# Order of the attention steps on the tensor engine: value products moved ahead of the next pair's scores, with the waits that go with them

A Trainium2 kernel in raw Bass, reviewed for correctness before it was run.

## The reference

~~~python
import jax, jax.numpy as jnp
from jax import lax
import numpy as np
D_MODEL = 1024
BATCH = 1
SEQ = 256
DEPTH = 1
N_HEADS = 8
HEAD_DIM = 64
ATTN_WIDTH = N_HEADS * HEAD_DIM
CONV_WIDTH = D_MODEL // 2
CONV_KERNEL = 31
MOBA_BLOCK = 256
MOBA_TOPK = 3
Q_CHUNK = 64
D_FF = 4 * D_MODEL
EPS = 1e-6
IN_COLS = 3 * ATTN_WIDTH + 2 * CONV_WIDTH + 2 * D_MODEL
kernel_name = "hybrid_moba_conformer_conv_block"
def rmsnorm(x, g):
    xf = x.astype(jnp.float32)
    y = xf * lax.rsqrt(jnp.mean(xf * xf, axis=-1, keepdims=True) + EPS)
    return (y * g.astype(jnp.float32)).astype(x.dtype)
def layernorm(x, g, b):
    xf = x.astype(jnp.float32)
    mu = jnp.mean(xf, axis=-1, keepdims=True)
    var = jnp.mean(jnp.square(xf - mu), axis=-1, keepdims=True)
    y = (xf - mu) * lax.rsqrt(var + EPS)
    return (y * g.astype(jnp.float32) + b.astype(jnp.float32)).astype(x.dtype)
def gather_blocks(blocks, idx):
    return jax.vmap(jax.vmap(lambda bl, ix: bl[ix]))(blocks, idx)
def moba_attention(q, k, v):
    b, h, s, dh = q.shape
    nb = -(-s // MOBA_BLOCK)
    s_pad = nb * MOBA_BLOCK
    pad = [(0, 0), (0, 0), (0, s_pad - s), (0, 0)]
    kb = jnp.pad(k, pad).reshape(b, h, nb, MOBA_BLOCK, dh)
    vb = jnp.pad(v, pad).reshape(b, h, nb, MOBA_BLOCK, dh)
    scale = dh ** -0.5
    k_mean = jnp.mean(kb.astype(jnp.float32), axis=3)
    gate = jnp.einsum('bhsd,bhnd->bhsn', q.astype(jnp.float32), k_mean)
    q_blk = jnp.arange(s) // MOBA_BLOCK
    past = jnp.arange(nb)[None, :] < q_blk[:, None]
    gate = jnp.where(past, gate, -jnp.inf)
    k_sel = max(1, min(MOBA_TOPK, nb - 1))
    top_val, top_idx = lax.top_k(gate, k_sel)
    sel_valid = jnp.isfinite(top_val)
    pos_in_block = jnp.arange(MOBA_BLOCK)
    n_chunks = s // Q_CHUNK
    def chunk(i):
        s0 = i * Q_CHUNK
        qc = lax.dynamic_slice_in_dim(q, s0, Q_CHUNK, axis=2)
        idx = lax.dynamic_slice_in_dim(top_idx, s0, Q_CHUNK, axis=2)
        ok = lax.dynamic_slice_in_dim(sel_valid, s0, Q_CHUNK, axis=2)
        k_g = gather_blocks(kb, idx)
        v_g = gather_blocks(vb, idx)
        own = s0 // MOBA_BLOCK
        k_own = lax.dynamic_index_in_dim(kb, own, axis=2, keepdims=False)
        v_own = lax.dynamic_index_in_dim(vb, own, axis=2, keepdims=False)
        l_sel = jnp.einsum('bhcd,bhckld->bhckl', qc, k_g).astype(jnp.float32) * scale
        l_sel = jnp.where(ok[..., None], l_sel, -jnp.inf)
        l_own = jnp.einsum('bhcd,bhld->bhcl', qc, k_own).astype(jnp.float32) * scale
        qpos = s0 + jnp.arange(Q_CHUNK)
        causal = (own * MOBA_BLOCK + pos_in_block)[None, :] <= qpos[:, None]
        l_own = jnp.where(causal, l_own, -jnp.inf)
        logits = jnp.concatenate([l_sel.reshape(b, h, Q_CHUNK, k_sel * MOBA_BLOCK), l_own], axis=-1)
        p = jax.nn.softmax(logits, axis=-1)
        p_sel = p[..., :k_sel * MOBA_BLOCK].reshape(b, h, Q_CHUNK, k_sel, MOBA_BLOCK)
        p_own = p[..., k_sel * MOBA_BLOCK:]
        o = (jnp.einsum('bhckl,bhckld->bhcd', p_sel, v_g.astype(jnp.float32))
             + jnp.einsum('bhcl,bhld->bhcd', p_own, v_own.astype(jnp.float32)))
        return o.astype(q.dtype)
    out = lax.map(chunk, jnp.arange(n_chunks))
    return out.transpose(1, 2, 0, 3, 4).reshape(b, h, s, dh)
def conformer_conv(u, w_dw, b_dw, ln_g, ln_b):
    a, g = jnp.split(u, 2, axis=-1)
    z = a * jax.nn.sigmoid(g)
    z = lax.conv_general_dilated(
        z, w_dw[:, None, :].astype(z.dtype), window_strides=(1,),
        padding=[(CONV_KERNEL - 1, 0)],
        dimension_numbers=('NWC', 'WIO', 'NWC'),
        feature_group_count=CONV_WIDTH) + b_dw
    z = layernorm(z, ln_g, ln_b)
    return jax.nn.silu(z)
def setup_inputs(seed: int = 0) -> dict:
    key = jax.random.key(seed)
    ks = jax.random.split(key, 20)
    n = jax.random.normal
    f = jnp.float32
    return {
        "x": n(ks[0], (BATCH, SEQ, D_MODEL), f),
        "g_mix": 1.0 + 0.02 * n(ks[1], (DEPTH, D_MODEL), f),
        "w_in": n(ks[2], (DEPTH, D_MODEL, IN_COLS), f) * D_MODEL ** -0.5,
        "b_glu": 0.02 * n(ks[3], (DEPTH, 2 * CONV_WIDTH), f),
        "w_dw": n(ks[4], (DEPTH, CONV_KERNEL, CONV_WIDTH), f) * CONV_KERNEL ** -0.5,
        "b_dw": 0.02 * n(ks[5], (DEPTH, CONV_WIDTH), f),
        "ln_g": 1.0 + 0.02 * n(ks[6], (DEPTH, CONV_WIDTH), f),
        "ln_b": 0.02 * n(ks[7], (DEPTH, CONV_WIDTH), f),
        "w_conv_pw": n(ks[8], (DEPTH, CONV_WIDTH, D_MODEL), f) * CONV_WIDTH ** -0.5,
        "b_conv_pw": 0.02 * n(ks[9], (DEPTH, D_MODEL), f),
        "w_attn_up": n(ks[10], (DEPTH, ATTN_WIDTH, D_MODEL), f) * ATTN_WIDTH ** -0.5,
        "w_out": n(ks[11], (DEPTH, D_MODEL, D_MODEL), f) * D_MODEL ** -0.5,
        "g_ffn": 1.0 + 0.02 * n(ks[12], (DEPTH, D_MODEL), f),
        "w_ff1": n(ks[13], (DEPTH, D_MODEL, D_FF), f) * D_MODEL ** -0.5,
        "w_ff2": n(ks[14], (DEPTH, D_FF, D_MODEL), f) * D_FF ** -0.5,
        "g_final": 1.0 + 0.02 * n(ks[15], (D_MODEL,), f),
    }
def reference(x, g_mix, w_in, b_glu, w_dw, b_dw, ln_g, ln_b, w_conv_pw, b_conv_pw,
              w_attn_up, w_out, g_ffn, w_ff1, w_ff2, g_final):
    b, s, _ = x.shape
    c_q = ATTN_WIDTH
    c_k = 2 * ATTN_WIDTH
    c_v = 3 * ATTN_WIDTH
    c_u = c_v + 2 * CONV_WIDTH
    c_ga = c_u + D_MODEL
    for l in range(DEPTH):
        h = rmsnorm(x, g_mix[l])
        proj = h @ w_in[l]
        q = proj[..., :c_q].reshape(b, s, N_HEADS, HEAD_DIM).transpose(0, 2, 1, 3)
        k = proj[..., c_q:c_k].reshape(b, s, N_HEADS, HEAD_DIM).transpose(0, 2, 1, 3)
        v = proj[..., c_k:c_v].reshape(b, s, N_HEADS, HEAD_DIM).transpose(0, 2, 1, 3)
        u = proj[..., c_v:c_u] + b_glu[l]
        gate_a = jax.nn.sigmoid(proj[..., c_u:c_ga])
        gate_c = jax.nn.sigmoid(proj[..., c_ga:])
        o = moba_attention(q, k, v).transpose(0, 2, 1, 3).reshape(b, s, ATTN_WIDTH)
        branch_a = o @ w_attn_up[l]
        cz = conformer_conv(u, w_dw[l], b_dw[l], ln_g[l], ln_b[l])
        branch_c = cz @ w_conv_pw[l] + b_conv_pw[l]
        merged = gate_a * branch_a + gate_c * branch_c
        x = x + merged @ w_out[l]
        h = rmsnorm(x, g_ffn[l])
        x = x + jnp.square(jax.nn.relu(h @ w_ff1[l])) @ w_ff2[l]
    return rmsnorm(x, g_final)
_drawn_inputs = setup_inputs
def setup_inputs(seed=0):
    import zlib
    import numpy as np
    out = dict(_drawn_inputs(seed))
    spreads = {}
    factors = {'g_mix': 6.01,
     'b_glu': 8.0,
     'b_dw': 12.966,
     'ln_g': 26.14,
     'ln_b': 26.5,
     'b_conv_pw': 18.977,
     'g_ffn': 8.832,
     'g_final': 8.102}
    for name, (base, spread) in spreads.items():
        noise = np.random.default_rng([zlib.crc32(name.encode()), seed]).standard_normal(out[name].shape)
        drawn = base * np.exp(spread * noise) if base else spread * noise
        out[name] = __import__('jax').numpy.asarray(drawn.astype(out[name].dtype))
    for name, factor in factors.items():
        out[name] = (out[name] * factor).astype(out[name].dtype)
    return out
~~~

## The kernel before

This version passed the check below.

Parts that the change does not touch are left out, as marked.

~~~python
from contextlib import ExitStack
import concourse.bass as bass
from concourse import mybir
P = 128
T = 256
TT = T // P
D = 1024
KD = D // P
HEADS, HD = 8, 64
A = HEADS * HD
C = D // 2
CC = C // P
TAPS = 31
F = 4 * D
W = 512
HK = 4
EPS = 1e-6
SCALE = HD ** -0.5
MASKED = -1e30
SLOTS = 4
WARM = 9
WARM_AGAIN = 5
AHEAD = 3
AHEAD_LOOP = 2
ORDER = [3, 4, 0, 1, 2, 5, 6, 7, 8]
UG, Q, K, V, GA, GC = 1, 2, 3, 4, 5, 7
U_ATTN = 2 * len(ORDER)
U_CONV = U_ATTN + 2
U_OUT = U_CONV + 2
U_FF = U_OUT + 4
FB = F // W
U_LOOP = U_FF + 2
U_LAST = U_LOOP + 4 * (FB - 1)
UNITS = U_LAST + 2
assert U_LOOP % SLOTS == 0
S_VEC = 1
GLU_AT = {2: 0, 4: 1}
S_QT, S_KT = 6, 8
S_ATT = 9
PAIRS = HEADS // 2
S_OLO = S_ATT + 6
S_GATE = 14
S_LN = 16
S_SILU = U_ATTN
CONV = [(tap, c) for tap in range(1, 10) for c in (0, 1)]
CONV += [(tap, c) for tap in range(1, 10) for c in (2, 3)]
CONV += [(tap, c) for tap in range(10, TAPS) for c in range(4)]
CONV_AT = {2: 6, 3: 12, 4: 9, 5: 9, 6: 9, 7: 9, 8: 9, 9: 6, 10: 8, 11: 8, 12: 8, 13: 12, 14: 10, 15: 5}
assert len(CONV) == sum(CONV_AT.values()) == (TAPS - 1) * 4
F32 = mybir.dt.float32
F32R = mybir.dt.float32r
BF16 = mybir.dt.bfloat16
ALU = mybir.AluOpType
ACT = mybir.ActivationFunctionType
AX = mybir.AxisListType
V_BGLU, V_BDW, V_LNG, V_LNB, V_GFFN = 0, 8, 12, 16, 20
VROWS = 28
# ... lines 58 to 60 left out
def conv_before(m):
    tap, c = CONV[m]
    return CONV.index((tap - 1, c)) if tap > 1 else None
def build(nc, x, g_mix, w_in, b_glu, w_dw, b_dw, ln_g, ln_b, w_conv_pw, b_conv_pw,
          w_attn_up, w_out, g_ffn, w_ff1, w_ff2, g_final, out):
# ... lines 66 to 73 left out
    def unit_source(n):
# ... lines 75 to 78 left out
        if n < U_OUT:
            v = wattn_v if n < U_CONV else wconv_v
            col = (n - U_ATTN) % 2
            return v[:, :, col * W:col * W + W]
# ... lines 83 to 90 left out
    with ExitStack() as ctx:
        def sb(name, shape, dt=F32):
            return ctx.enter_context(nc.sbuf_tensor(name, shape, dt))
        def sem(name):
            return ctx.enter_context(nc.semaphore(name))
# ... lines 96 to 110 left out
        PAD = TAPS - 1
# ... lines 112 to 129 left out
        ln_var = sb("ln_var", [P, TT])
        smax = sb("smax", [P, PAIRS, 4])
        nbias = sb("nbias", [P, PAIRS, 4])
        psums = sb("psums", [P, PAIRS, 4])
        rinv = sb("rinv", [P, PAIRS, 4])
        gmix_rows = o_t[0:KD, 2, 0:P]
        vec_rows = o_t[0:VROWS, 0, 0:P]
# ... lines 137 to 141 left out
        ps = ctx.enter_context(nc.psum_tensor("ps", [P, 8, W], F32))
# ... lines 143 to 176 left out
        const_made = sem("const_made")
        ident_made = sem("ident_made")
        vec_tr = sem("vec_tr")
        vec_made = sem("vec_made")
# ... lines 181 to 185 left out
        rstd_made = sem("rstd_made")
        evac = sem("evac")
        gate_made = sem("gate_made")
        glu_tr = sem("glu_tr")
# ... lines 190 to 202 left out
        qk_tr = sem("qk_tr")
        qk_made = sem("qk_made")
        mask_made = sem("mask_made")
        scored = sem("scored")
# ... lines 207 to 214 left out
        norm_made = sem("norm_made")
        ot_made = sem("ot_made")
        o_hi = sem("o_hi")
        o_lo = sem("o_lo")
# ... lines 219 to 248 left out
        def _(sp):
# ... lines 250 to 274 left out
            with sp.Fori(0, FB - 1) as i:
                for j in range(4):
                    if j < 2:
                        source = wff1_v[:, HK * j:HK * j + HK, bass.ds(i * W + W, W)]
                    else:
                        source = wff2_v[bass.ds(i, 1), :, :, (j - 2) * W:(j - 1) * W].rearrange("f p c n -> p (f c) n")
                    sp.wait_ge(lo_made, i * 4 + (U_LOOP + j - SLOTS + 1))
# ... lines 282 to 289 left out
        def _(pool):
            nc.gpsimd.memset(ident[:], 0.0).then_inc(const_made, 1)
            pool.wait_ge(const_made, 1)
            nc.gpsimd.affine_select(out=ident[:], in_=ident[:], compare_op=ALU.not_equal, fill=1.0, base=0,
                                    pattern=[[-1, P]], channel_multiplier=1).then_inc(ident_made, 1)
            nc.gpsimd.memset(mask[:], 0.0).then_inc(const_made, 1)
            nc.gpsimd.memset(half_neg[:], -0.5).then_inc(const_made, 1)
            nc.gpsimd.memset(z[:, :, 0:PAD], 0.0).then_inc(const_made, 1)
            pool.wait_ge(const_made, 2)
            nc.gpsimd.affine_select(out=mask[:], in_=mask[:], compare_op=ALU.is_ge, fill=MASKED, base=0,
                                    pattern=[[0, TT], [-1, P]], channel_multiplier=1).then_inc(mask_made, 1)
            pool.wait_ge(ident_made, 1)
            pool.wait_ge(const_made, 3)
            def inverse_root(k, source, count):
# ... lines 304 to 311 left out
        def _(act):
            act.dma_start(gmix_rows, g_mix.rearrange("l (c p) -> (l c) p", p=P)).then_inc(gmix_full, 16)
            def high(n):
                act.wait_ge(raw_full[n % SLOTS], raw_count(n))
                if n >= SLOTS:
                    act.wait_ge(used, n - SLOTS + 1)
                part = slice(0, HK) if n > 3 else slice(2, HK)
                nc.scalar.copy(w_hi[:, n % SLOTS, part], raw[:, n % SLOTS, part]).then_inc(hi_made, 1)
            act.wait_ge(zero_made, 1)
# ... lines 321 to 351 left out
            def take(b):
# ... lines 353 to 362 left out
                elif b == V:
                    dst, fn = v_nat[:], ACT.Copy
                else:
                    g, col = divmod(b - GA, 2)
                    dst, fn = gates[:, g, :, col * W:col * W + W], ACT.Sigmoid
                for t in range(TT):
                    last = nc.scalar.activation(dst[:, t], ps[:, bank + t], fn, scale=rstd[:, 0, t:t + 1])
                last.then_inc(evac, 1)
            def qk_out(i, bank):
                act.wait_ge(qk_tr, i + 1)
                nc.scalar.copy(qk_t[:, i], chunks(bank)).then_inc(qk_made, 1)
            def exps(p):
                act.wait_ge(nbias_made, p + 1)
# ... lines 376 to 393 left out
            def o_out(p):
                act.wait_ge(pv_done, p + 1)
                nc.scalar.copy(o_t[:, p], o_pair()).then_inc(ot_made, 1)
            def probs_out(p):
                act.wait_ge(p_tr, p + 1)
# ... lines 399 to 406 left out
            for n in range(U_LOOP):
# ... lines 408 to 436 left out
                if n < U_ATTN and n % 2 == 1 and 0 < n // 2 < GA:
                    take(n // 2)
                if S_ATT + 2 <= n < S_ATT + 2 + PAIRS:
                    o_out(n - S_ATT - 2)
                if S_ATT + 1 <= n <= S_ATT + PAIRS:
                    probs_out(n - S_ATT - 1)
                if S_ATT <= n < S_ATT + PAIRS:
                    exps(n - S_ATT)
                    normalise(n - S_ATT)
                if n == S_ATT + PAIRS - 1:
                    take(GA)
                if n < U_ATTN and n % 2 == 1 and n // 2 > GA:
                    take(n // 2)
                if n == S_GATE:
                    act.wait_ge(evac, GA + 1)
                    part = gates[:, 0, :, 0:W]
                    nc.scalar.activation(part, part, ACT.Sigmoid).then_inc(gate_made, 1)
                if n == S_OLO:
                    act.wait_ge(ot_made, PAIRS)
                    nc.scalar.copy(b_hi[:, 0:CC], o_t[:]).then_inc(o_hi, 1)
                if n == S_SILU:
# ... lines 458 to 470 left out
                if n in (U_OUT + 3, U_FF):
                    half = 0 if n == U_OUT + 3 else 1
                    act.wait_ge(h_tr, half + 1)
                    for c in range(4):
# ... lines 475 to 481 left out
            def cross_out(blocks, units):
                for half in range(2):
                    if half == 0:
                        act.wait_ge(ff1_half, blocks)
                    else:
                        act.wait_ge(used, units)
                    nc.scalar.copy(hid[:, 2 * half:2 * half + 2],
# ... lines 489 to 519 left out
        def _(dve):
# ... lines 521 to 562 left out
            def conv_products(step):
                for m in conv_share(step):
                    tap, c = CONV[m]
                    if tap == 1:
                        dve.wait_ge(conv_first, c + 1)
                    else:
                        dve.wait_ge(conv_step, conv_before(m) + 1)
                    w = tap * CC + c
# ... lines 571 to 588 left out
            def tile_products(n, t):
                if t == 0:
                    dve.wait_ge(tile_done, n - U_CONV + 1)
                else:
                    dve.wait_ge(used, n + 1)
            for n in range(U_LOOP):
                if n in GLU_AT:
# ... lines 596 to 602 left out
                    dve.wait_ge(const_made, 4)
                if S_ATT <= n < S_ATT + PAIRS:
                    row_max(n - S_ATT)
                if n == S_LN:
                    dve.wait_ge(conv_tr, 1)
# ... lines 608 to 635 left out
                if n in (U_ATTN, U_ATTN + 1):
                    col = n - U_ATTN
                    dve.wait_ge(used, n + 1)
                    dve.wait_ge(evac, len(ORDER))
                    dve.wait_ge(gate_made, 1)
                    for t in range(TT):
                        nc.vector.tensor_tensor(nat[:, t, col * W:col * W + W], ps[:, 2 * (1 - col) + t],
                                                gates[:, 0, t, col * W:col * W + W], ALU.mult).then_inc(m_attn, 1)
                if n in (U_CONV + 1, U_OUT):
                    col, bank = n - U_CONV - 1, (TB, SB0)[n - U_CONV - 1]
                    for t in range(TT):
                        dve.wait_ge(m_hi, 2 * col + t + 1)
                        tok = slice(t * P, t * P + P)
                        nc.vector.tensor_tensor(a_lo[:, 4 * col:4 * col + 4, tok], tile_chunks(bank, t),
                                                a_hi[:, 4 * col:4 * col + 4, tok].bitcast(F32),
                                                ALU.subtract).then_inc(m_lo, 1)
                if n in (U_CONV, U_CONV + 1):
                    col = n - U_CONV
                    dve.wait_ge(m_attn, 2 * col + 2)
                    for t in range(TT):
                        tile_products(n, t)
                        g = gates[:, 1, t, col * W:col * W + W]
                        nc.vector.tensor_tensor(g, ps[:, 2 * (1 - col) + t], g, ALU.mult).then_inc(m_conv, 1)
                        dve.wait_ge(m_conv, 2 * col + t + 1)
                        part = nat[:, t, col * W:col * W + W]
                        nc.vector.tensor_tensor(part, part, gates[:, 1, t, col * W:col * W + W], ALU.add).then_inc(merged, 1)
                if n in (U_OUT + 3, U_FF):
                    half = 0 if n == U_OUT + 3 else 1
                    for c in range(4):
                        k = 4 * half + c
                        dve.wait_ge(h_hi, k // 2 * 2 + 2)
                        nc.vector.scalar_tensor_tensor(out=b_lo[:, k], in0=chunks(2 - 2 * half)[:, c],
                                                       scalar=vec[:, V_GFFN + k:V_GFFN + k + 1],
                                                       in1=b_hi[:, k].bitcast(F32), op0=ALU.mult,
                                                       op1=ALU.subtract).then_inc(h_lo, 1)
                if n in (U_OUT + 2, U_OUT + 3):
                    col = n - U_OUT - 2
                    for t in range(TT):
                        tile_products(n, t)
                        part = res[:, t, col * W:col * W + W]
                        nc.vector.tensor_tensor(part, ps[:, 2 * (1 - col) + t], part, ALU.add).then_inc(res2, 1)
                if n == U_FF:
                    dve.wait_ge(sq_made, 2 * TT)
                    nc.vector.tensor_scalar(ms[:, 1], sq_sum[:, 1, 0:TT], 1.0 / D, EPS, ALU.mult, ALU.add).then_inc(ms_made, 1)
                    dve.wait_ge(ms_made, 3)
                    nc.vector.reciprocal(rsq[:], ms[:, 1]).then_inc(rsq_made, 1)
                if n == S_OLO:
                    conv_products(n)
                if n and n + AHEAD < U_LOOP + AHEAD_LOOP:
                    low(n + AHEAD)
                if S_ATT <= n < S_ATT + PAIRS:
                    inverse(n - S_ATT)
                if n != S_OLO:
                    conv_products(n)
                if n == S_OLO:
                    dve.wait_ge(o_hi, 1)
                    nc.vector.tensor_tensor(b_lo[:, 0:CC], o_t[:], b_hi[:, 0:CC].bitcast(F32),
                                            ALU.subtract).then_inc(o_lo, 1)
            def hidden_sum(crosses):
                for half in range(2):
                    pair = slice(2 * half, 2 * half + 2)
                    dve.wait_ge(cross_made, crosses + (half + 1))
                    nc.vector.tensor_tensor(hid[:, pair], ps[:, TB + 2 * half:TB + 2 * half + 2, 0:T], hid[:, pair],
                                            ALU.add).then_inc(sum_made, 1)
            def hidden_square(blocks):
                dve.wait_ge(sum_made, blocks * 2)
                nc.vector.scalar_tensor_tensor(out=hid_sq, in0=hid, scalar=0.0, in1=hid, op0=ALU.max,
                                               op1=ALU.mult).then_inc(square_made, 1)
            def hidden_low(hi, lo, blocks):
                dve.wait_ge(f_hi, blocks)
                nc.vector.tensor_tensor(lo[:, 0:4], hid_sq, hi[:, 0:4].bitcast(F32), ALU.subtract).then_inc(f_lo, 1)
            hidden_sum(0)
            hidden_square(1)
            with dve.Fori(0, FB - 1) as i:
                for j in range(4):
                    slot = (j + AHEAD_LOOP) % SLOTS
                    dve.wait_ge(hi_made, i * 4 + (U_LOOP + j + AHEAD_LOOP + 1))
                    nc.vector.tensor_tensor(w_lo[:, slot], raw[:, slot], w_hi[:, slot].bitcast(F32),
                                            ALU.subtract).then_inc(lo_made, 1)
                    if j == 0:
                        hidden_low(a_hi, a_lo, i + 1)
                    if j == 1:
                        hidden_sum(i * 2 + 2)
                        dve.wait_ge(f_lo, i + 1)
                        hidden_square(i + 2)
            hidden_low(b_hi, b_lo, FB)
            dve.wait_ge(rsq_made, 1)
            dve.wait_ge(bc_full, 16)
            for t in range(TT):
                for col in range(2):
                    part = slice(col * W, col * W + W)
                    dve.wait_ge(ff_done, 2 * t + col + 1)
                    nc.vector.scalar_tensor_tensor(out=res[:, t, part], in0=ps[:, 2 * t + col], scalar=rsq[:, t:t + 1],
                                                   in1=res[:, t, part], op0=ALU.mult, op1=ALU.add).then_inc(y_made, 1)
                    dve.wait_ge(y_made, 2 * t + col + 1)
                    nc.vector.tensor_tensor(gates[:, 0, t, part], res[:, t, part], gfin_bc[:, part],
                                            ALU.mult).then_inc(y_scaled, 1)
                    dve.wait_ge(sq_made, 2 * TT + 2 * t + col + 1)
                    if col == 0:
                        nc.vector.tensor_scalar(sq_sum[:, 1, 2 + t:3 + t], sq_sum[:, 2, 2 * t:2 * t + 1], 1.0 / D, EPS,
                                                ALU.mult, ALU.add).then_inc(mean_part, 1)
                dve.wait_ge(mean_part, t + 1)
                nc.vector.scalar_tensor_tensor(out=ms[:, 2, t:t + 1], in0=sq_sum[:, 2, 2 * t + 1:2 * t + 2], scalar=1.0 / D,
                                               in1=sq_sum[:, 1, 2 + t:3 + t], op0=ALU.mult, op1=ALU.add).then_inc(ms_made, 1)
                dve.wait_ge(rstd_made, 3 + t)
                nc.vector.tensor_scalar(res[:, t, 0:W], gates[:, 0, t, 0:W], rstd[:, 3 + t, 0:1], None,
                                        ALU.mult).then_inc(out_made, 1)
        @block.tensor
        def _(pe):
            def transpose(dst, src):
                return nc.tensor.transpose(dst, src, ident[0:src.shape[0], 0:src.shape[0]])
            def transpose_chunks(bank, source):
                for c in range(4):
                    for t in range(TT):
                        last = transpose(chunks(bank)[:, c, t * P:t * P + P], source(t, c))
                return last
            def products(slot, k, hi, lo, bank, t, start, stop, seeded=False):
                dst = ps[:, bank]
                tok = slice(t * P, t * P + P)
                nc.tensor.matmul(dst, lo[:, tok], w_hi[:, slot, k], start=start, stop=False, skip_group_check=seeded)
                nc.tensor.matmul(dst, hi[:, tok], w_hi[:, slot, k], start=False, stop=False, skip_group_check=seeded)
                return nc.tensor.matmul(dst, hi[:, tok], w_lo[:, slot, k], start=False, stop=stop, skip_group_check=seeded)
            def weights(n):
                pe.wait_ge(hi_made, n + 1)
                pe.wait_ge(lo_made, n + 1)
            def unit(n, hi, lo, first, bank, start, stop, between=None, place=HK - 1, tiles=False,
                     seeded=False):
                weights(n)
                for t in range(TT):
                    for k in range(HK):
                        last = products(n % SLOTS, k, hi[:, first + k], lo[:, first + k], bank(t), t,
                                        start and k == 0, stop and k == HK - 1, seeded)
                        if tiles and t == 0 and k == HK - 1:
                            last.then_inc(tile_done, 1)
                        if t == 0 and k == place and between is not None:
                            between()
                last.then_inc(used, 1)
            pe.wait_ge(zero_made, 1)
            for _ in range(WARM):
                nc.tensor.matmul(ps[:, 0], zero_b[:, 0:P], zero_b[:], start=True, stop=True)
            pe.wait_ge(ident_made, 1)
            pe.wait_ge(gmix_full, 16)
            transpose(ps[:, SB0, 0:KD], gmix_rows).then_inc(gmix_tr, 1)
            for t in range(TT):
                pe.wait_ge(x_full[t], 16)
                for k in range(KD):
                    last = transpose(x_chunk(k)[:, t * P:t * P + P], res[:, t, k * P:k * P + P])
                    if t == TT - 1 and k % 2 == 1:
                        last.then_inc(x_tr, 1)
            for _ in range(WARM_AGAIN):
                nc.tensor.matmul(ps[:, 0], zero_b[:, 0:P], zero_b[:], start=True, stop=True)
            def high_products(n, k):
                for t in range(TT):
                    tok = slice(t * P, t * P + P)
                    nc.tensor.matmul(ps[:, t], a_lo[:, HK * n + k, tok], w_hi[:, n, k], start=n == 0 and k == 0, stop=False)
                    nc.tensor.matmul(ps[:, t], a_hi[:, HK * n + k, tok], w_hi[:, n, k], start=False, stop=False)
            def low_products(n, k):
                for t in range(TT):
                    tok = slice(t * P, t * P + P)
                    last = nc.tensor.matmul(ps[:, t], a_hi[:, HK * n + k, tok], w_lo[:, n, k], start=False,
                                            stop=n == 1 and k == HK - 1)
                return last
            for k in (0, 1):
                pe.wait_ge(xt_lo, k + 1)
                pe.wait_ge(first_hi[k], 1)
                high_products(0, k)
            pe.wait_ge(first_lo, 1)
            for k in (0, 1):
                low_products(0, k)
            pe.wait_ge(xt_lo, 4)
            pe.wait_ge(hi_made, 1)
            for k in (2, 3):
                high_products(0, k)
            pe.wait_ge(lo_made, 1)
            for k in (2, 3):
                last = low_products(0, k)
            last.then_inc(used, 1)
            pe.wait_ge(xt_lo, 6)
            pe.wait_ge(second_hi, 1)
            for k in (0, 1):
                high_products(1, k)
            pe.wait_ge(second_lo, 1)
            for k in (0, 1):
                low_products(1, k)
            pe.wait_ge(xt_lo, KD)
            pe.wait_ge(hi_made, 2)
            for k in (2, 3):
                high_products(1, k)
            pe.wait_ge(lo_made, 2)
            for k in (2, 3):
                last = low_products(1, k)
            last.then_inc(used, 1)
            def scores(p):
                for s, at, keys in ((1, 0, 256), (0, 256, 128)):
                    for h in range(2):
                        rows = slice(HD * h, HD * h + HD)
                        last = nc.tensor.matmul(ps[:, SB0 + h, at:at + keys], qk_t[rows, 0, p, s * P:s * P + P],
                                                qk_t[rows, 1, p, 0:keys], start=True, stop=True)
                last.then_inc(scored, 1)
            def probs_transposed(p):
                pe.wait_ge(norm_made, p + 1)
                if p:
                    pe.wait_ge(pt_made, p)
                if p > 1:
                    pe.wait_ge(ot_made, p - 1)
                for h in range(2):
                    for blk, at in enumerate((512 + P * h, 256 * h, 256 * h + P)):
                        o = (3 * h + blk) * P
                        last = transpose(ps[:, TB + o // W, o % W:o % W + P], probs[:, at:at + P])
                last.then_inc(p_tr, 1)
            def values(p):
                pe.wait_ge(pt_made, p + 1)
                if p:
                    pe.wait_ge(ot_made, p)
                for kb in range(2):
                    for h in range(2):
                        head = slice(HD * (2 * p + h), HD * (2 * p + h) + HD)
                        at = 3 * h * P + 2 * P * kb
                        last = nc.tensor.matmul(o_pair()[HD * h:HD * h + HD, kb * P:T], v_nat[:, kb, head],
                                                probs_t[:, at:at + T - kb * P], start=kb == 0, stop=kb == 1)
                last.then_inc(pv_done, 1)
            def glu_transposed(hb):
                pe.wait_ge(vec_made, 2)
                pe.wait_ge(evac, hb + 1)
                for c in (2 * hb, 2 * hb + 1):
                    for part in range(2):
                        for t in range(TT):
                            col = hb * W + part * (W // 2) + c % 2 * P
                            last = transpose(ps[:, TB + c, part * T + t * P:part * T + t * P + P], nat[:, t, col:col + P])
                    last.then_inc(glu_tr, 1)
            for n in range(1, U_ATTN):
                b, half = divmod(n, 2)
                if half == 0 and b >= 2:
                    pe.wait_ge(evac, b - 1)
                if n == 2:
                    pe.wait_ge(third_lo, 1)
                if n == 3:
                    pe.wait_ge(fourth_lo, 1)
                if n > 1:
                    unit(n, a_hi, a_lo, HK * half, lambda t: 2 * (b % 2) + t, half == 0, half == 1,
                         (lambda: glu_transposed(GLU_AT[n])) if n in GLU_AT else None)
                if n == S_VEC:
                    pe.wait_ge(vec_full, 16 * 6)
                    transpose(ps[:, SB0 + 1, 0:VROWS], vec_rows)
                    transpose(ps[:, SB0 + 1, P:P + TAPS * CC], dw_rows).then_inc(vec_tr, 1)
                if n == S_QT:
                    pe.wait_ge(evac, Q + 1)
                    pe.wait_ge(z_made, CC)
                    transpose_chunks(TB, lambda t, c: nat[:, t, c * P:c * P + P]).then_inc(qk_tr, 1)
                if n == S_KT:
                    pe.wait_ge(evac, K + 1)
                    transpose_chunks(SB0, lambda t, c: nat[:, t, W + c * P:W + c * P + P]).then_inc(qk_tr, 1)
                if S_ATT <= n < S_ATT + PAIRS:
                    if n == S_ATT:
                        pe.wait_ge(qk_made, 2)
                    else:
                        pe.wait_ge(exp_made, n - S_ATT)
                    scores(n - S_ATT)
                if S_ATT + 1 <= n <= S_ATT + PAIRS:
                    probs_transposed(n - S_ATT - 1)
                if S_ATT + 2 <= n < S_ATT + 2 + PAIRS:
                    if n == S_ATT + 2:
                        pe.wait_ge(evac, V + 1)
                    values(n - S_ATT - 2)
                if n == S_LN:
                    pe.wait_ge(conv_step, (TAPS - 1) * CC)
                    pe.wait_ge(ot_made, PAIRS)
                    for t in range(TT):
                        for c in range(CC):
                            last = transpose(ps[:, TB + t, c * P:c * P + P], conv[:, c, t * P:t * P + P])
                    last.then_inc(conv_tr, 1)
            def zn_transposed():
                pe.wait_ge(zn_made, 1 + TT)
                transpose_chunks(SB0, lambda t, c: zn[:, t, c * P:c * P + P]).then_inc(zn_tr, 1)
            def merged_transposed(col, bank):
                for t in range(TT):
                    pe.wait_ge(merged, 2 * col + t + 1)
                    for c in range(4):
                        last = transpose(tile_chunks(bank, t)[:, c], nat[:, t, col * W + c * P:col * W + c * P + P])
                    last.then_inc(m_tr, 1)
            def res_transposed(col):
                pe.wait_ge(res2, 2 * col + 2)
                transpose_chunks(2 - 2 * col, lambda t, c: res[:, t, col * W + c * P:col * W + c * P + P]).then_inc(h_tr, 1)
            for col in range(2):
                pe.wait_ge(o_lo, 1)
                pe.wait_ge(evac, len(ORDER) - 1 + col)
                unit(U_ATTN + col, b_hi, b_lo, 0, lambda t: 2 * (1 - col) + t, True, True,
                     zn_transposed if U_ATTN + col == S_SILU else None)
            for col in range(2):
                pe.wait_ge(bias_set, 2 * col + 2)
                pe.wait_ge(cz_lo, 2)
                unit(U_CONV + col, b_hi, b_lo, CC, lambda t: 2 * (1 - col) + t, False, True,
                     (lambda: merged_transposed(0, TB)) if col == 1 else None, tiles=True, seeded=True)
            for half in range(2):
                for col in range(2):
                    if half == 0:
                        pe.wait_ge(m_lo, 2)
                        pe.wait_ge(merged, 2 * col + 2)
                    else:
                        pe.wait_ge(m_lo, 4)
                    unit(U_OUT + 2 * half + col, a_hi, a_lo, HK * half, lambda t: 2 * (1 - col) + t, half == 0, half == 1,
                         ((lambda: merged_transposed(1, SB0)) if half == 0 and col == 0 else
                          (lambda: res_transposed(0)) if half == 1 and col == 1 else None),
                         place=1 if half == 1 else HK - 1, tiles=True)
            def up(slot, j, between=None, place=0, sums=None):
                for c in range(4):
                    cols = slice(c * P, c * P + P)
                    if sums is not None and c % 2 == 0:
                        pe.wait_ge(sum_made, sums + (c // 2 + 1))
                    for k in range(HK):
                        kk = HK * j + k
                        nc.tensor.matmul(ps[:, TB + c], w_hi[:, slot, k, cols], b_both[:, kk].rearrange("p a t -> p (a t)"),
                                         start=kk == 0, stop=False)
                        last = nc.tensor.matmul(ps[:, TB + c, 0:T], w_lo[:, slot, k, cols], b_hi[:, kk],
                                                start=False, stop=kk == KD - 1)
                    if j == 1 and c == 1:
                        last.then_inc(ff1_half, 1)
                    if c == place and between is not None:
                        between()
                last.then_inc(used, 1)
            for half in range(2):
                pe.wait_ge(h_lo, 4 * half + 4)
                weights(U_FF + half)
                up((U_FF + half) % SLOTS, half, (lambda: res_transposed(1)) if half == 0 else None)
            def hidden_block(i, first):
                for j in range(4):
                    pe.wait_ge(hi_made, i * 4 + (U_LOOP + j + 1))
                    pe.wait_ge(lo_made, i * 4 + (U_LOOP + j + 1))
                    if j < 2:
                        up(j, j, sums=i * 2 if j == 0 else None)
                        continue
                    if j == 2:
                        pe.wait_ge(f_lo, i + 1)
                    for t in range(TT):
                        for k in range(HK):
                            last = products(j, k, a_hi[:, k], a_lo[:, k], 2 * t + j - 2, t, first and k == 0, False)
                    last.then_inc(used, 1)
            hidden_block(0, True)
            with pe.Fori(1, FB - 1) as i:
                hidden_block(i, False)
            weights(U_LAST + 1)
            pe.wait_ge(f_lo, FB)
            for t in range(TT):
                for col in range(2):
                    for k in range(HK):
                        last = products(col, k, b_hi[:, k], b_lo[:, k], 2 * t + col, t, False, k == HK - 1)
                    last.then_inc(ff_done, 1)
_INS = ['x', 'g_mix', 'w_in', 'b_glu', 'w_dw', 'b_dw', 'ln_g', 'ln_b', 'w_conv_pw', 'b_conv_pw',
        'w_attn_up', 'w_out', 'g_ffn', 'w_ff1', 'w_ff2', 'g_final']
_OUTS = [((1, 256, 1024), 'float32')]
def kernel(**inputs):
    import numpy as _np
    import concourse.bacc as _bacc
    from concourse import mybir as _mybir
    from concourse.bass_utils import run_bass_kernel_spmd as _run
    nc = _bacc.Bacc("TRN2", target_bir_lowering=False, num_devices=1)
    arrays, args = {}, []
    for name in _INS:
        a = _np.ascontiguousarray(inputs[name])
        arrays[f"in_{name}_dram"] = a
        args.append(nc.dram_tensor(f"in_{name}_dram", a.shape, _mybir.dt.from_np(a.dtype), kind="ExternalInput").ap())
    for i, (shape, dtype) in enumerate(_OUTS):
        dt = _mybir.dt.from_np(_np.dtype(dtype))
        args.append(nc.dram_tensor(f"out_{i}_dram", shape, dt, kind="ExternalOutput").ap())
    build(nc, *args)
    r = _run(nc, [arrays], core_ids=[0])
    got = tuple(r.results[0][f"out_{i}_dram"] for i in range(len(_OUTS)))
    return got[0]
~~~

## The change

The change issues the value products of an earlier head pair before the scores of the next pair, for the steps where both are due. The tensor engine then has ready work while the exponentials of the previous pair are still running, and the attention output of a pair is evacuated earlier. The last two pairs keep their old place after the probability transposes. The waits on `ot_made`, `evac`, `qk_made` and `ident_made` are set to match the new order.

~~~diff
--- before.py
+++ after.py
@@ -835,10 +835,10 @@
             def probs_transposed(p):
                 pe.wait_ge(norm_made, p + 1)
                 if p:
                     pe.wait_ge(pt_made, p)
-                if p > 1:
-                    pe.wait_ge(ot_made, p - 1)
+                if p:
+                    pe.wait_ge(ot_made, min(p, PAIRS - 2))
                 for h in range(2):
                     for blk, at in enumerate((512 + P * h, 256 * h, 256 * h + P)):
                         o = (3 * h + blk) * P
                         last = transpose(ps[:, TB + o // W, o % W:o % W + P], probs[:, at:at + P])
@@ -884,19 +884,22 @@
                     transpose_chunks(TB, lambda t, c: nat[:, t, c * P:c * P + P]).then_inc(qk_tr, 1)
                 if n == S_KT:
                     pe.wait_ge(evac, K + 1)
                     transpose_chunks(SB0, lambda t, c: nat[:, t, W + c * P:W + c * P + P]).then_inc(qk_tr, 1)
+                if n == S_ATT + 2:
+                    pe.wait_ge(evac, V + 1)
+                if n == S_ATT:
+                    pe.wait_ge(qk_made, 2)
+                    pe.wait_ge(ident_made, 3)
+                if S_ATT + 2 <= n < S_ATT + PAIRS:
+                    values(n - S_ATT - 2)
                 if S_ATT <= n < S_ATT + PAIRS:
-                    if n == S_ATT:
-                        pe.wait_ge(qk_made, 2)
-                    else:
+                    if n > S_ATT:
                         pe.wait_ge(exp_made, n - S_ATT)
                     scores(n - S_ATT)
                 if S_ATT + 1 <= n <= S_ATT + PAIRS:
                     probs_transposed(n - S_ATT - 1)
-                if S_ATT + 2 <= n < S_ATT + 2 + PAIRS:
-                    if n == S_ATT + 2:
-                        pe.wait_ge(evac, V + 1)
+                if S_ATT + PAIRS <= n < S_ATT + 2 + PAIRS:
                     values(n - S_ATT - 2)
                 if n == S_LN:
                     pe.wait_ge(conv_step, (TAPS - 1) * CC)
                     pe.wait_ge(ot_made, PAIRS)
~~~

## The check

The check is the build for the chip, then a run in the instruction-level simulator with its race detector on. The run must end, and the outputs must be finite and agree with the reference within bounds. The ways it can end:

A. it passes
B. a data race: two accesses to the same memory (SBUF, PSUM or DRAM) that nothing orders, a PSUM bank conflict among them
C. a semaphore race: a wait that different increments can meet, or an increment or clear that is not ordered with a wait and can change what the wait sees
D. deadlock or hang: instructions wait on each other for ever, whether the build finds the cycle, the simulator stops, or the run times out
E. NaN or inf turns up in an output or on the way
F. wrong values: finite, but they differ from the reference by more than the check allows
G. a read of memory that was never written or still holds another tile's data, or an access out of bounds
H. the build refuses the kernel: no space, an operand or instruction that the hardware rules do not allow, or a check of the builder such as low-precision accumulation
I. the chip stops the program with an error

## The review, before the run

**New order on the tensor engine.** With S_ATT = 9 and PAIRS = 4:
- n=9: scores(0).
- n=10: scores(1), probs_transposed(0).
- n=11: values(0), scores(2), probs_transposed(1).
- n=12: values(1), scores(3), probs_transposed(2).
- n=13: probs_transposed(3), values(2).
- n=14: values(3).

Each pair still gets each step exactly once. The conditions `S_ATT + 2 <= n < S_ATT + PAIRS` (11, 12) and `S_ATT + PAIRS <= n < S_ATT + 2 + PAIRS` (13, 14) do not overlap.

**`ot_made` in `probs_transposed`.** The wait is now `min(p, PAIRS - 2)`, which gives 1, 2, 2 for p = 1, 2, 3.
- Before probs_transposed(1), values(0) has been issued, and ACT's o_out(0) at n=11 needs only `pv_done` 1. It runs before ACT's probs_out(1), so there is no cycle.
- For p=2, o_out(1) at n=12 follows values(1). This is safe.
- For p=3, values(2) comes after the transpose, so 3 would deadlock and 2 is correct. It also covers every value product issued by then, so no unread o_pair result is in PSUM when the transposes write.

**`probs_t` reuse.** `values(p)` waits for `pt_made` p + 1. ACT calls `o_out(n - S_ATT - 2)`, which waits for `pv_done`, ahead of `probs_out(n - S_ATT - 1)`. The buffer is therefore not overwritten under a value product. Safe.

**o_pair reuse.** `values(p)` still waits for `ot_made` p. Safe.

**Scores banks.** `scores(n - S_ATT)` keeps `exp_made` at n - S_ATT for n > 9, so the wait on the bank's reader is unchanged.

**`evac` at n=11.** The wait for V + 1 = 4 now stands before values(0). ACT's take(3) runs at its n=7, and take(GA) only at n=12, so 4 is reached without anything from step 11. Safe.

**`ident_made` at n=9.** This place deserves the least trust. The new line is `pe.wait_ge(ident_made, 3)`.
- The only increment shown is Pool's `affine_select(out=ident[:], ...).then_inc(ident_made, 1)`. It stands in no loop, so the semaphore ends at 1.
- The other constants go elsewhere: the four memsets signal `const_made`, and the mask's `affine_select` signals `mask_made`.
- The other two waits on the semaphore, `pool.wait_ge(ident_made, 1)` and the tensor engine's own before the first transpose, both ask for 1. They fit a total of one.
- The tensor-engine block is shown in full and adds no increment. A rescue would have to sit in the omitted lines of the sync engine, Pool, ACT or DVE, under a semaphore that names one finished object. Nothing in the attention step needs a third event of that name.

With a total of 1, the tensor engine finishes unit 9 and then sits at that wait for ever. scores(0) is never issued, so `scored` stays at 0. DVE's row_max(0) then has nothing to read, `nbias_made` stays short, and ACT stops in exps(0). The weight stream stops too. No other engine can release the tensor engine, so the run cannot end.

**Shapes, layouts, numerics.** No operand, slice or start/stop flag changes. The arithmetic is the same in another order of issue, so a wrong value or a NaN has no source here. Pool's identity was already ordered by the earlier wait for 1, so no read of unwritten memory is added.

**Chances.** A 4%, B 2%, C 1%, D 91%, E 0%, F 1%, G 0%, H 1%, I 0%.

Forecast: D

## The result

The version deadlocked.

~~~text
DeadlockException: Deadlock detected!
simulate(): machine quiescent with 32 timeline(s) still parked — deadlock:
  core 0 I-1478: parked on DeviceAcquire { device: Engine { engine: PE, component: WAIT_STAGE }, role: OTHER, parts: DeviceParts { mask: 65535, mode: 0 } }
  core 0 I-1478: parked on SemWait { wait: SyncWait { sync_type: semaphore, id: 130, ant_name: Some("ident_made"), wait_mode: sem_ge_imm, wait_value: Some(3), wait_reg: None }, receive_overhead_ns: 29 }
  core 0 I-1479: parked on DeviceAcquire { device: Engine { engine: PE, component: WAIT_STAGE }, role: OTHER, parts: DeviceParts { mask: 65535, mode: 0 } }
  core 0 I-1480: parked on DeviceAcquire { device: Engine { engine: PE, component: WAIT_STAGE }, role: OTHER, parts: DeviceParts { mask: 65535, mode: 0 } }
  core 0 I-1481: parked on DeviceAcquire { device: Engine { engine: PE, component: WAIT_STAGE }, role: OTHER, parts: DeviceParts { mask: 65535, mode: 0 } }
  core 0 I-1484: parked on DeviceAcquire { device: Engine { engine: PE, component: WAIT_STAGE }, role: OTHER, parts: DeviceParts { mask: 65535, mode: 0 } }
  core 0 I-192: parked on SemWait { wait: SyncWait { sync_type: semaphore, id: 137, ant_name: Some("ms_made"), wait_mode: sem_ge_imm, wait_value: Some(2), wait_reg: None }, receive_overhead_ns: 35 }
  core 0 I-194: parked on DeviceAcquire { device: Engine { engine: Pool, component: WAIT_STAGE }, role: OTHER, parts: DeviceParts { mask: 65535, mode: 0 } }
  core 0 I-196: parked on DeviceAcquire { device: Engine { engine: Pool, component: WAIT_STAGE }, role: OTHER, parts: DeviceParts { mask: 65535, mode: 0 } }
  core 0 I-2439: parked on DeviceAcquire { device: Engine { engine: Pool, component: WAIT_STAGE }, role: OTHER, parts: DeviceParts { mask: 65535, mode: 0 } }
  core 0 I-317: parked on DeviceAcquire { device: Engine { engine: Activation, component: WAIT_STAGE }, role: OTHER, parts: DeviceParts { mask: 65535, mode: 0 } }
  core 0 I-317: parked on SemWait { wait: SyncWait { sync_type: semaphore, id: 161, ant_name: Some("nbias_made"), wait_mode: sem_ge_imm, wait_value: Some(1), wait_reg: None }, receive_overhead_ns: 8 }
  core 0 I-318: parked on DeviceAcquire { device: Engine { engine: Activation, component: WAIT_STAGE }, role: OTHER, parts: DeviceParts { mask: 65535, mode: 0 } }
  core 0 I-319: parked on DeviceAcquire { device: Engine { engine: Activation, component: WAIT_STAGE }, role: OTHER, parts: DeviceParts { mask: 65535, mode: 0 } }
[cut]
~~~

## The repair

A later version passed the same check. Against the failing version:

~~~diff
--- before.py
+++ after.py
@@ -883,19 +883,18 @@
                     pe.wait_ge(z_made, CC)
                     transpose_chunks(TB, lambda t, c: nat[:, t, c * P:c * P + P]).then_inc(qk_tr, 1)
                 if n == S_KT:
                     pe.wait_ge(evac, K + 1)
                     transpose_chunks(SB0, lambda t, c: nat[:, t, W + c * P:W + c * P + P]).then_inc(qk_tr, 1)
                 if n == S_ATT + 2:
                     pe.wait_ge(evac, V + 1)
                 if n == S_ATT:
                     pe.wait_ge(qk_made, 2)
-                    pe.wait_ge(ident_made, 3)
                 if S_ATT + 2 <= n < S_ATT + PAIRS:
                     values(n - S_ATT - 2)
                 if S_ATT <= n < S_ATT + PAIRS:
                     if n > S_ATT:
                         pe.wait_ge(exp_made, n - S_ATT)
                     scores(n - S_ATT)
                 if S_ATT + 1 <= n <= S_ATT + PAIRS:
                     probs_transposed(n - S_ATT - 1)
                 if S_ATT + PAIRS <= n < S_ATT + 2 + PAIRS:
~~~

## Why

**The fault.** The new line `pe.wait_ge(ident_made, 3)`, under `if n == S_ATT:`, asks for more than the semaphore is given. The only increment of `ident_made` in the printed code is on Pool's `affine_select(out=ident[:], ...)`, which ends in `.then_inc(ident_made, 1)`. It stands outside any loop and adds 1 once. The neighbouring setup work signals other semaphores: the memsets signal `const_made`, and the mask's `affine_select` signals `mask_made`. The tensor engine's block is printed whole and adds nothing to `ident_made`. The printed total is therefore 1 against a wait for 3.

**Order of events.**
- The code sets S_ATT = 9. In the tensor engine's step n = 9, `unit(9)` is issued first, then `pe.wait_ge(qk_made, 2)`, then the new wait, then `scores(0)`.
- Pool's increment stands near the top of Pool's program. The tensor engine already waited for it with `pe.wait_ge(ident_made, 1)` before its first transpose. The giver has thus come and gone when the waiter arrives. This is not a ring of two engines: no printed instruction is left to supply the missing counts.
- The tool shows this wait. I-1478 is parked on `ident_made` with `sem_ge_imm` and `wait_value: Some(3)`. I-1479, I-1480, I-1481 and I-1484 are parked on the PE `WAIT_STAGE`.

**The other parked engines follow.**
- `scores(0)` stands after the wait, so its `last.then_inc(scored, 1)` never happens.
- On ACT, step 9 runs `take(4)` and then `exps(0)`, whose first line is `act.wait_ge(nbias_made, p + 1)` with p = 0. The tool shows I-317 on `nbias_made` with value 1.
- DVE calls `row_max(0)` in its own step 9. The body is left out, but `nbias_made` had not reached 1, which fits a wait for the scores.
- I-192 waits for `ms_made` 2, and I-194, I-196 and I-2439 are parked on Pool's `WAIT_STAGE`. DVE's third `ms_made` is awaited at U_FF, so the second comes earlier. Its line is left out; step 16, the layer norm, is a likely place.

**The repair.** It deletes one line, `pe.wait_ge(ident_made, 3)`, and changes nothing else. That version passed. This is a cure and not a silencing. By the printed code, the wait guarded nothing the earlier wait for 1 had not already ordered, and the passing run had the race detector on.

The rest of the change stands unaltered in the passing version: the earlier `values` for steps 11 and 12, the moved `pe.wait_ge(evac, V + 1)`, and `pe.wait_ge(ot_made, min(p, PAIRS - 2))`. None of it is the fault.

**Not settled.** The message does not print the value that `ident_made` reached. A second increment in a left-out line would give the same message; the run shows only that 3 was not reached. The full list of parked timelines is cut.

## On a chip

It would very probably hang on a chip too: the Trainium skill, "Debugging Trainium Hangs", names unsatisfiable semaphore waits among the usual causes of kernel hangs and describes the execute then ending in a timeout. The code supplies the rest, since the tensor engine waits for a count that is never given. It was not run on a chip.

## The review in hindsight

The forecast was right. The step that decided it was counting the givers of `ident_made`: one `affine_select` outside any loop, the two other waits both asking for 1, and no increment in the tensor engine's block. The review then placed the wait after unit 9 and before `scores(0)` and predicted that ACT would stop in `exps(0)`, which the `nbias_made` line bears out.

One line of it was wrong, without changing the outcome: "The wait for V + 1 = 4 now stands before values(0). ACT's take(3) runs at its n=7". The constants read `UG, Q, K, V, GA, GC = 1, 2, 3, 4, 5, 7`, so V + 1 is 5, and the block it needs is `take(4)`, which ACT issues at n = 9. That is still ahead of `exps(0)`, and nothing printed makes it wait for step 11, so the verdict of safe holds.

## What to carry to other kernels

When a reorder adds or moves waits, list every increment of each semaphore waited on, multiply by the loop trips, and compare the total with the wait's number. A setup semaphore raised once cannot satisfy a wait for more than that one increment adds, however harmless the wait looks beside correct ones. In the deadlock report, look first for the parked wait whose semaphore no remaining instruction can raise; the other parked engines may only be starved behind it.
